# A change to a kernel

A Trainium2 kernel in raw Bass. Each change is traced through the code before it is run; then its result is given, and at the end why.

## The inputs

From the reference program:

~~~python
D_MODEL = 1024
BATCH = 1
SEQ = 512
DEPTH = 2
MEM_LEN = 256
EPS = 1e-6
N_EVEN = (DEPTH + 1) // 2
N_ODD = DEPTH // 2
HEAD_DIM = 64
SWA_Q_HEADS = (D_MODEL // 2) // HEAD_DIM
SWA_KV_HEADS = SWA_Q_HEADS // 4
WINDOW = 128
SWA_Q_COLS = SWA_Q_HEADS * HEAD_DIM
SWA_KV_COLS = SWA_KV_HEADS * HEAD_DIM
SWA_COLS = SWA_Q_COLS + 2 * SWA_KV_COLS
RWKV_HEADS = (D_MODEL // 2) // HEAD_DIM
RWKV_WIDTH = RWKV_HEADS * HEAD_DIM
RWKV_DECAY_RANK = 64
RWKV_A_RANK = 64
RWKV_GATE_RANK = 128
RWKV_COLS = 3 * RWKV_WIDTH + RWKV_DECAY_RANK + RWKV_A_RANK + RWKV_GATE_RANK
RWKV_LN_EPS = 64e-5
EVEN_IN_COLS = SWA_COLS + RWKV_COLS
EVEN_MIX_WIDTH = SWA_Q_COLS + RWKV_WIDTH
GLA_HEADS = 4
GLA_KEY_WIDTH = D_MODEL // 2
GLA_VAL_WIDTH = D_MODEL
GLA_DK = GLA_KEY_WIDTH // GLA_HEADS
GLA_DV = GLA_VAL_WIDTH // GLA_HEADS
GLA_GATE_RANK = 16
GLA_GATE_NORM = 16.0
GLA_CHUNK = 64
ODD_IN_COLS = 2 * GLA_KEY_WIDTH + 2 * GLA_VAL_WIDTH + GLA_GATE_RANK
XA_HEADS = 4
XA_HEAD_DIM = 128
~~~

The reference program's inputs, by name, type and shape:

~~~text
x: float32 [1, 512, 1024]
mem: float32 [1, 256, 1024]
norm_mix: float32 [2, 1024]
norm_xattn: float32 [2, 1024]
norm_moe: float32 [2, 1024]
norm_final: float32 [1024]
ev_w_in: float32 [1, 1024, 2560]
ev_sinks: float32 [1, 8]
ev_mu: float32 [1, 1792]
ev_w0: float32 [1, 512]
ev_w2: float32 [1, 64, 512]
ev_a0: float32 [1, 512]
ev_a2: float32 [1, 64, 512]
ev_g2: float32 [1, 128, 512]
ev_k_k: float32 [1, 512]
ev_k_a: float32 [1, 512]
ev_r_k: float32 [1, 8, 64]
ev_lnx_w: float32 [1, 512]
ev_lnx_b: float32 [1, 512]
ev_w_out: float32 [1, 1024, 1024]
od_w_in: float32 [1, 1024, 3088]
od_gate_up: float32 [1, 16, 512]
od_gate_b: float32 [1, 512]
od_onorm: float32 [1, 256]
od_w_out: float32 [1, 1024, 1024]
mem_norm: float32 [1024]
mem_wk: float32 [1024, 512]
mem_wv: float32 [1024, 512]
xa_wq: float32 [2, 1024, 512]
xa_wo: float32 [2, 512, 1024]
moe_w_group: float32 [2, 1024, 4]
moe_b_group: float32 [2, 4]
moe_w_expert: float32 [2, 1024, 32]
moe_b_expert: float32 [2, 32]
moe_w1: float32 [2, 32, 1024, 512]
moe_w3: float32 [2, 32, 1024, 512]
moe_w2: float32 [2, 32, 512, 1024]
~~~

## The kernel

This version passes the check below. Parts that the changes do not touch are left out, as marked.

~~~python
from contextlib import ExitStack
import concourse.bass as bass
from concourse import mybir
from concourse.alu_op_type import AluOpType as ALU
F32 = mybir.dt.float32
I32 = mybir.dt.int32
U32 = mybir.dt.uint32
ACT = mybir.ActivationFunctionType
AX = mybir.AxisListType
P = 128
SEQ, D, MEM = 512, 1024, 256
KD = D // P
TT = SEQ // P
MT = MEM // P
HD = 64
CH = 128
NCH = SEQ // CH
LEVELS = 7
SQUARE = 5
EPS = 1e-6
GN_EPS = 64e-5
DECAY = 0.6065306597126334
GATE_NORM = 16.0
NEG = -1e30
NG, NE, NX = 4, 8, 32
NR = NG + NX
BLK = 64
NBLK = 52
NPAIR = NBLK // 2
MIN_TRIPS, MAX_TRIPS = 2 * SEQ // BLK // 2, (2 * SEQ // BLK + NX) // 2
EXPERT = (3, 0)
FF = 512
SUM_BANKS = (0, 1, 5, 7)
PARAMS = {}
NPAR = 0
# ... lines 36 to 40 left out
LOADS = [("ev_kvx", 0), ("ev_q", 2), ("ev_k", 1), ("ev_r", 2), ("ev_v", 0), ("ev_o0", 1), ("ev_o1", 2),
# ... lines 42 to 45 left out
DMAS_OF = {"ev_q": 16, "ev_kvx": 2, "ev_o0": 3, "ev_o1": 3}
DONE = {"ev_kvx": ("proj_done", 8), "ev_q": ("proj_done", 6), "ev_k": ("proj_done", 12), "ev_r": ("ck_y", NCH),
# ... lines 48 to 52 left out
PLAN_V = 5
SCORES_AT, TURN_AT, PV_AT, SUM_AT = (1, 6, 12, 18), (5, 11, 17, 22), (6, 12, 18, 23), (8, 11)
LORA_BANK = (2, 3, 4, 5, 6, 7, 2, 3)
SCORES = [(1, 0), (1, 1), (0, 0), (0, 1)]
TURN_BANK = (0, 2, 3, 1)
def use_of(name):
    slot, loaded, former = dict(LOADS)[name], 0, None
    for n, sl in LOADS:
        if sl == slot:
            loaded += 16 * DMAS_OF.get(n, 1)
            if n == name:
                return slot, loaded, former
            former = DONE[n]
class Steps:
    def __init__(self, eng, sem):
        self.eng, self.sem, self.n, self.base = eng, sem, 0, 0
    def did(self, ins):
        ins.then_inc(self.sem, 1)
        self.n += 1
    def settle(self):
        self.eng.wait_ge(self.sem, self.base + self.n)
    def then(self, ins):
        self.did(ins)
        self.settle()
    def enter(self, i, per):
        self.outer, self.per = self.base + self.n, per
        self.base, self.n = i * per + self.outer, 0
    def leave(self, trips):
        assert self.n == self.per, (self.n, self.per)
        self.base, self.n = 0, self.outer + trips * self.per
def halves(ap, l):
    blocks = ap.rearrange("p (b h w) -> p b h w", h=2, w=1 << l)
    return blocks[:, :, 0, :], blocks[:, :, 1, :]
def trunk(nc, a, hrows, out):
    with ExitStack() as ctx:
        KB = 1024
        cursor = [16512]
        def sb(name, shape, dt=F32, at=None):
            size = 4
            for n in shape[1:]:
                size *= n
            if at is None:
                at = cursor[0]
                cursor[0] += -(-size // 32) * 32
            return nc.alloc_sbuf_tensor_at(name, shape, dt, offset=at, align_bytes=4)
        XT = sb("XT", [P, KD, SEQ])
        HT_AT = cursor[0]
        HT = sb("HT", [P, KD, SEQ])
        RING = cursor[0]
        W = [sb(f"W{i}", [P, 4096]) for i in range(6)]
        W8 = [w[:, :].rearrange("p (k n) -> p k n", k=8) for w in W]
        W4 = [w[:, :].rearrange("p (k n) -> p k n", k=4) for w in W]
        WORK = cursor[0]
# ... lines 106 to 119 left out
        def col(name, k):
            c = PARAMS[name][0] + k
            return par[:, c:c + 1]
# ... lines 123 to 131 left out
        SO = sb("SO", [P, 4, SEQ], at=WORK + 48 * KB)
# ... lines 133 to 140 left out
        sp = sb("sp", [P, 8, 2 * P], at=S3 + 16 * KB)
        spT = sb("spT", [P, 16 * P], at=S3 + 24 * KB)
        AR = sb("AR", [P, 4, 2, CH], at=S3)
        BT = sb("BT", [P, 4, CH], at=S3 + 4 * KB)
        KT = sb("KT", [P, 4, CH], at=S3 + 6 * KB)
        TOK = sb("TOK", [P, 4, 512], at=S3 + 8 * KB)
        MA = [sb(f"MA{b}", [P, 4, 2, 2, CH], at=(S3 + 16 * KB, RING + 32 * KB)[b]) for b in range(2)]
        MK = sb("MK", [P, 4, 2, 2, CH], at=S3 + 24 * KB)
        XI = [sb(f"XI{r}", [P, 4, CH], at=S3 + (32 + 8 * r) * KB) for r in range(2)]
        XJ = [sb(f"XJ{r}", [P, 4, CH], at=S3 + (34 + 8 * r) * KB) for r in range(2)]
        TL = [sb(f"TL{r}", [P, 4, CH], at=S3 + (36 + 8 * r) * KB) for r in range(2)]
        UL = [sb(f"UL{r}", [P, 4, CH], at=S3 + (38 + 8 * r) * KB) for r in range(2)]
        AKV = sb("AKV", [P, 512], at=HT_AT)
        WT = sb("WT", [P, 4, CH], at=HT_AT + 2 * KB)
        Us = sb("Us", [P, 4, 2, HD], at=HT_AT + 4 * KB)
        CS = sb("CS", [P, 4, CH], at=HT_AT + 6 * KB)
# ... lines 157 to 161 left out
        VC = sb("VC", [P, 4, CH], at=WORK + 68 * KB)
        Ep = sb("Ep", [P, 4, CH], at=WORK + 70 * KB)
        Epp = Dp
        KN = sb("KN", [P, 4, SEQ], at=S3 + 32 * KB)
# ... lines 166 to 169 left out
        RH = sb("RH", [P, 4, CH], at=WORK + 56 * KB)
# ... lines 171 to 262 left out
        ysb = sb("ysb", [P, D], at=M3 + 8 * KB)
        hs = [sb(f"hs{b}", [P, FF], at=M3 + 12 * KB + 2 * KB * b) for b in range(2)]
        sl = [sb(f"sl{b}", [P, 4, BLK], at=M3 + 16 * KB + KB * b) for b in range(2)]
        act_ = [sb(f"act{b}", [P, 4, BLK], at=M3 + 18 * KB + KB * b) for b in range(2)]
        spread = sb("spread", [P, SEQ], at=M3 + 20 * KB)
        osb = sb("osb", [P, TT, D], at=WORK)
        ps = ctx.enter_context(nc.psum_tensor("ps", [P, 8, 512], F32))
        s = {n: ctx.enter_context(nc.semaphore(n)) for n in (
            "v_step", "a_step", "g_step",
            "ident_in", "consts", "par_in", "par_turned", "par_ready", "x_in", "x_turned", "lora_in",
            "xt_ready", "sq_ready", "sum_ready", "rstd_ready", "h_ready", "proj_done", "proj_taken", "res_done",
            "sm_scored", "sm_max", "sm_exp", "sm_norm", "sm_turned", "sm_pt", "sm_pv", "sm_out",
            "shifted", "lora_done", "lora_taken", "kk_max", "pre_a", "pre_p", "post_v", "post_a", "post_p",
            "ck_scan", "ck_mid", "ck_cs", "ck_rh", "ck_sn", "ck_exp", "ck_el", "ck_vc", "ck_turned", "ck_tok", "ck_mat", "ck_masked", "ck_kmat", "ck_kraw", "ck_kmask", "ck_y", "ck_y_in", "ck_s",
            "iv_tl", "iv_tr", "iv_u", "iv_ul", "iv_v", "iv_x", "akv_done", "akv_in", "wt_done", "wt_in", "u_done", "u_in",
            "g_cs", "g_exp", "g_scaled", "g_copied", "g_turned", "g_tok", "g_mat", "g_masked", "g_y", "g_sq", "g_sum", "g_ln", "g_rs",
            "g_added", "g_state", "g_half", "g_out",
            "mem_in", "mem_turned", "gup_in",
            "wr_in", "plan_v", "plan_a", "plan_p", "plan_g", "first_in", "slots_in", "h_turned", "h_taken", "h_stored",
            "xg_turned", "xgT_in", "hh_done", "hs_in", "hs_turned", "sl_in", "act_in", "y_done", "y_in",
            "xg_in", "spread_in", "added", "add_in", "gb_step", "go",
            "f_turned", "f_taken", "out_stored")}
        w_loaded = [ctx.enter_context(nc.semaphore(f"w_loaded{i}")) for i in range(3)]
        w13_in, w2_in = ([ctx.enter_context(nc.semaphore(f"{n}{b}")) for b in range(2)] for n in ("w13_in", "w2_in"))
        block = ctx.enter_context(nc.Block())
        @block.sync
        def _(sp):
            sources = {
                "ev_kvx": [(W8[0][:, :, 0:256], a["ev_w_in"][0][:, 512:768]), (W8[0][:, :, 256:512], a["ev_w_in"][0][:, 2304:2560])],
                "ev_r": [(W8[2], a["ev_w_in"][0][:, 768:1280])],
                "ev_k": [(W8[1], a["ev_w_in"][0][:, 1280:1792])],
                "ev_v": [(W8[0], a["ev_w_in"][0][:, 1792:2304])],
                "xk": [(W8[0], a["mem_wk"])], "xv": [(W8[1], a["mem_wv"])],
                "xq0": [(W8[2], a["xa_wq"][0])], "xq1": [(W8[0], a["xa_wq"][1])],
                "xo0": [(W4[0], a["xa_wo"][0])], "xo1": [(W4[1], a["xa_wo"][1])],
                "od_q": [(W8[0], a["od_w_in"][0][:, 0:512])], "od_k": [(W8[1], a["od_w_in"][0][:, 512:1024])],
                "od_v0": [(W8[2], a["od_w_in"][0][:, 1024:1536])], "od_v1": [(W8[0], a["od_w_in"][0][:, 1536:2048])],
                "od_gd": [(W8[1][:, :, 0:16], a["od_w_in"][0][:, 2048:2064])],
                "od_og0": [(W8[2], a["od_w_in"][0][:, 2064:2576])], "od_og1": [(W8[0], a["od_w_in"][0][:, 2576:3088])],
                "od_o0": [(W8[1], a["od_w_out"][0][:, 0:512])], "od_o1": [(W8[2], a["od_w_out"][0][:, 512:1024])],
            }
            sources["ev_q"] = [(W8[2].rearrange("p k (j g d) -> p k j g d", j=4, g=2)[:, k, :, g, :],
                                a["ev_w_in"][0][k * P:k * P + P, 256 * g:256 * g + 256].rearrange("p (j d) -> p j d", j=4))
                               for k in range(KD) for g in range(2)]
            for h, name in enumerate(("ev_o0", "ev_o1")):
                w = a["ev_w_out"][0][:, 512 * h:512 * h + 512]
                dst = W8[dict(LOADS)[name]]
                sources[name] = [(dst[0:64, 0:4, :], w[0:256, :].rearrange("(j d) n -> d j n", d=HD)),
                                 (dst[64:128, 0:4, :], w[256:512, :].rearrange("(j d) n -> d j n", d=HD)),
                                 (dst[:, 4:8, :], w[512:1024, :].rearrange("(k p) n -> p k n", p=P))]
            def load(name):
                slot, _, former = use_of(name)
                if former:
                    sp.wait_ge(s[former[0]], former[1])
                for dst, src in sources[name]:
                    if len(dst.shape) == 3 and len(src.shape) == 2:
                        src = src.rearrange("(k p) n -> p k n", p=P)
                    sp.dma_start(dst, src).then_inc(w_loaded[slot], 16)
            def up_weights(L, b, e):
                w1, w3 = (a[k][L][e][0].rearrange("(p k) n -> p k n", p=P) for k in ("moe_w1", "moe_w3"))
                sp.dma_start(W8[EXPERT[b]], w1).then_inc(w13_in[b], 16)
                sp.dma_start(W8[EXPERT[b] + 1], w3).then_inc(w13_in[b], 16)
            def down_weights(L, b, e):
                sp.dma_start(W4[EXPERT[b] + 2], a["moe_w2"][L][e][0].rearrange("(p k) n -> p k n", p=P)).then_inc(w2_in[b], 16)
            def experts(L, pairs):
                def expert(b, i):
                    e = sp.value_load(bei[0:1, bass.ds(i * 2 + b, 1)], min_val=0, max_val=NX - 1)
                    return bass.ds(e, 1)
                def up(b, i):
                    e = expert(b, i)
                    sp.wait_ge(s["hh_done"], i * 2 + (pairs * 2 + (b + L + 1)))
                    up_weights(L, b, e)
                def down(b, i):
                    e = expert(b, i)
                    sp.wait_ge(s["y_done"], i * 2 + (pairs * 2 + (b + L + 1)))
                    down_weights(L, b, e)
                sp.wait_ge(s["first_in"], L + 1)
                sp.wait_ge(s["plan_p"], 3 * L + 1)
                e = sp.value_load(bei[0:1, 1:2], min_val=0, max_val=NX - 1)
                up_weights(L, 1, bass.ds(e, 1))
                sp.wait_ge(s["xg_in"], pairs * 16 + 16 * (L + 1))
                down_weights(L, 1, bass.ds(e, 1))
                sp.wait_ge(s["plan_v"], PLAN_V * (L + 1))
                trips = sp.value_load(nit[0:1, 0:1], min_val=MIN_TRIPS, max_val=MAX_TRIPS)
                up(0, 1)
                up(1, 1)
                down(0, 1)
                with sp.Fori(2, trips) as i:
                    up(0, i)
                    down(1, i - 1)
                    up(1, i)
                    down(0, i)
                down(1, trips - 1)
                return trips
            def first_expert(L, pairs):
                sp.wait_ge(s["res_done"], 8 + 16 * L)
                up_weights(L, 0, slice(0, 1))
                down_weights(L, 0, slice(0, 1))
            for i, (name, _) in enumerate(LOADS[:LAYER0_LOADS]):
                load(name)
                if name == "xk":
                    first_expert(0, 0)
            pairs = experts(0, 0)
            sp.wait_ge(s["y_done"], pairs * 2 + 2)
            for name, _ in LOADS[LAYER0_LOADS:]:
                load(name)
# ... lines 369 to 372 left out
            for t in range(TT):
                sp.wait_ge(s["f_taken"], t + 1)
                sp.dma_start(dst[t], osb[:, t, :]).then_inc(s["out_stored"], 16)
            sp.wait_ge(s["out_stored"], 16 * TT)
        @block.gpsimd
        def _(pool):
# ... lines 379 to 385 left out
            st.then(g.memset(cst[:, 1:2], GN_EPS))
            pool.sem_inc(s["ident_in"], 1)
            st.then(g.memset(pair[:, :], 0.0))
            for r in range(2):
# ... lines 390 to 395 left out
            for l in range(LEVELS):
                h = 1 << l
                half = level[:, l, :].rearrange("p (b h w) -> p b h w", h=2, w=h)[:, :, 1, :]
                st.then(g.memset(half, 1.0))
                st.then(g.affine_select(out=half, in_=half, compare_op=ALU.is_ge, fill=0.0, base=0,
# ... lines 401 to 413 left out
                def from_middle(c, t, CS=CS, Dp=Dp):
                    pool.wait_ge(s["ck_scan"], c + 1)
                    pool.sem_inc(s["go"], 1)
                    g.tensor_tensor(CS[:, :, :], CS[:, :, :], mid.unsqueeze(2).broadcast_to([P, 4, CH]), ALU.subtract).then_inc(s["ck_mid"], 1)
                    pool.wait_ge(s["ck_mid"], c + 1)
                    pool.sem_inc(s["go"], 1)
                    g.tensor_tensor(Dp[:, :, :], CS[:, :, :], SGt[:, :, t], ALU.subtract).then_inc(s["ck_cs"], 1)
                def values(c):
                    if c:
                        pool.wait_ge(s["ck_turned"], 4 * c)
                    g.tensor_copy(VC[:, :, :], Vt[:, :, c * CH:c * CH + CH]).then_inc(s["ck_vc"], 1)
                def mask_keys(c, i):
                    q, r = SCORES[i]
                    part = MK[:, 2 * q:2 * q + 2, r, :, :].rearrange("p j x t -> p j (x t)")
                    pool.wait_ge(s["ck_kraw"], 4 * c + i + 1)
                    g.tensor_tensor(part, part, tri[:, :, :].rearrange("p x t -> p (x t)").unsqueeze(1).broadcast_to([P, 2, 2 * CH]),
                                    ALU.mult).then_inc(s["ck_kmask"], 1)
                def mask_level(c, l):
                    pool.wait_ge(s["iv_u"], c * (2 * LEVELS - 2) + 2 * (l - 1))
                    g.tensor_tensor(TL[1][:, :, :], MA[c % 2][:, :, 1, 0, :],
                                    level[:, l, :].unsqueeze(1).broadcast_to([P, 4, CH]), ALU.mult).then_inc(s["iv_tr"], 1)
# ... lines 435 to 465 left out
            def odd():
# ... lines 467 to 469 left out
                def copy(c):
                    pool.wait_ge(s["g_added"], c + 1)
                    g.tensor_copy(gkc[c % 2][:, :, :], gk[:, :, c * CH:c * CH + CH])
                    g.tensor_copy(gvc[c % 2][:, :], gv[:, c, :]).then_inc(s["g_copied"], 1)
# ... lines 474 to 484 left out
            def moe(L, pairs):
# ... lines 486 to 488 left out
                g.iota(tokid[:, :], pattern=[[P, TT]], base=1, channel_multiplier=1,
                       allow_small_or_imprecise_dtypes=True).then_inc(s["plan_g"], 1)
                def gather(column):
                    st2.then(g.tensor_copy(idc[:, :], column))
                    pool.sem_inc(s["go"], 1)
                    g.indirect_dma_start(out=xg[:, :], out_offset=None, in_=hrows[:, :],
                                         in_offset=bass.IndirectOffsetOnAxis(ap=idc[:, :], axis=0),
                                         bounds_check=SEQ - 1, oob_is_err=False).then_inc(s["xg_in"], 16)
                st.then(g.memset(xg[:, :], 0.0))
                st2 = Steps(pool, s["gb_step"])
                st2.base = pairs + L
                pool.wait_ge(s["slots_in"], L + 1)
                pool.wait_ge(s["h_stored"], 16 * TT * (L + 1))
                gather(idx[:, 0:1])
                pool.wait_ge(s["plan_v"], PLAN_V * (L + 1))
                trips = pool.value_load(nit[0:1, 0:1], min_val=MIN_TRIPS, max_val=MAX_TRIPS)
                with pool.Fori(0, trips) as i:
                    st2.enter(i, 1)
                    pool.wait_ge(s["xg_in"], (i + (pairs + L + 1)) * 16)
                    pool.wait_ge(s["xg_turned"], i + (pairs + L + 2))
                    gather(idx[:, bass.ds(i + 1, 1)])
                pool.wait_ge(s["xg_in"], (trips + 1 + pairs + L) * 16)
# ... lines 511 to 517 left out
        def _(act):
# ... lines 519 to 537 left out
            def norm(src, squares, width, early=False):
                for q in range(4):
                    if early:
                        act.wait_ge(s["xt_ready"], n["xt"] - 6 + 2 * q)
                    sc.activation(squares[:, 2 * q:2 * q + 2, :], src[:, 2 * q:2 * q + 2, :], ACT.Square).then_inc(s["sq_ready"], 1)
                n["norm"] += 1
                act.wait_ge(s["sum_ready"], n["norm"])
                if n["norm"] > 1:
                    act.wait_ge(s["h_ready"], 8 * (n["norm"] - 1))
                inverse_root(rs[:, 0:width], ps[:, 7, 0:width], D, 0).then_inc(s["rstd_ready"], 1)
            def inverse_root(dst, src, count, eps, sem=None, value=None):
                ins = sc.activation(dst, src, ACT.Ln, bias=cst[:, eps:eps + 1], scale=1.0 / count)
                if sem is None:
                    st.then(ins)
                else:
                    ins.then_inc(sem, 1)
                    act.wait_ge(sem, value)
                return sc.activation(dst, dst, ACT.Exp, scale=-0.5)
            def take(dst, src=None, last=True, func=ACT.Copy, **k):
                act.wait_ge(s["proj_done"], n["proj"] + 1)
                if src is None:
                    src = ps[:, n["proj"] % 2, :]
                ins = sc.activation(dst, src, func, **k)
                if last:
                    ins.then_inc(s["proj_taken"], 1)
                    n["proj"] += 1
# ... lines 564 to 566 left out
                def swa_exp(b):
                    act.wait_ge(s["sm_max"], b + 1)
                    for h in range(8):
                        sc.activation(sp[:, h, :], sp[:, h, :], ACT.Exp, bias=snm[:, h:h + 1], accum_out=sden[:, h:h + 1])
                    sc.activation(ses, ses, ACT.Exp).then_inc(s["sm_exp"], 1)
                def swa_pt(b):
                    act.wait_ge(s["sm_turned"], b + 1)
                    sc.activation(spT[:, :].rearrange("p (b n) -> p b n", b=4), ps[:, 4:8, :], ACT.Copy).then_inc(s["sm_pt"], 1)
                def swa_out(b):
                    act.wait_ge(s["sm_pv"], b + 1)
                    sc.activation(SO[:, :, b * P:b * P + P], ps[:, 2, :].rearrange("p (j q) -> p j q", j=4), ACT.Copy).then_inc(s["sm_out"], 1)
                tiles = [X2[:, 0, :], X2[:, 1, :]] + [t[:, j, :] for t in (Kt, Rt, Vt) for j in range(4)]
                mus = [12, 13] + list(range(4, 8)) + list(range(4)) + list(range(8, 12))
                def tile(i):
                    take(tiles[i], func=ACT.Copy, scale=omu[:, mus[i]:mus[i] + 1], last=False)
                    if i >= 2:
                        act.wait_ge(s["shifted"], i - 1)
                    take(shf[:, i % 2, :], func=ACT.Copy, scale=col("ev_mu", mus[i]))
                def lora_tile(i):
                    j, r = i // 2, i % 2
                    act.wait_ge(s["lora_done"], i + 1)
                    sc.activation((SGt, At)[r][:, j, :], ps[:, LORA_BANK[i], :], ACT.Sigmoid,
                                  bias=col("ev_w0", 4 * r + j)).then_inc(s["lora_taken"], 1)
                def square_keys(j):
                    act.wait_ge(s["shifted"], 3 + j)
                    sc.activation(Vt[:, j, :], Kt[:, j, :], ACT.Square, scale=col("ev_k_k", j)).then_inc(s["pre_a"], 1)
                def decays(c, CS=CS, Dp=Dp, Em=Em):
                    act.wait_ge(s["ck_cs"], c + 1)
                    sc.activation(Ep[:, :, :], CS[:, :, :], ACT.Exp, scale=-DECAY)
                    sc.activation(Em[:, :, :], CS[:, :, :], ACT.Exp, scale=DECAY)
                    sc.activation(Dp[:, :, :], Dp[:, :, :], ACT.Exp, scale=-DECAY)
                    sc.activation(pc, mid, ACT.Exp, scale=-DECAY).then_inc(s["ck_exp"], 1)
# ... lines 599 to 644 left out
                def turned(c, k):
                    act.wait_ge(s["ck_turned"], 4 * c + k + 1)
                    sc.activation(TOK[:, k, :], ps[:, TURN_BANK[k], :], ACT.Copy).then_inc(s["ck_tok"], 1)
# ... lines 648 to 693 left out
                def exps(t):
                    act.wait_ge(s["sm_max"], off + t + 1)
                    for h in range(4):
                        q = 4 * (t % 2) + h
                        ins = sc.activation(xp[:, t % 2, h, :], ps[:, 4 + 2 * (t % 2) + h // 2, MEM * (h % 2):MEM * (h % 2) + MEM], ACT.Exp,
                                            bias=snm[:, q:q + 1], scale=P ** -0.5, accum_out=sden[:, q:q + 1])
                    ins.then_inc(s["sm_exp"], 1)
# ... lines 701 to 744 left out
            def moe(L, pairs):
                for o, k, w in ((0, NG, a["moe_w_group"]), (NG, NX, a["moe_w_expert"])):
                    act.dma_start(wr[:, :, o:o + k], w[L].rearrange("(k p) n -> p k n", p=P)).then_inc(s["wr_in"], 16)
                norm(XT, HT, SEQ, early=True)
                for t in range(TT):
                    act.wait_ge(s["h_turned"], TT * L + t + 1)
                    sc.activation(hk[:, t, :].rearrange("p (k q) -> p k q", k=KD),
                                  ps[:, 2 * (t % 2):2 * (t % 2) + 2, :].rearrange("p b (q k) -> p k (b q)", k=KD), ACT.Copy).then_inc(s["h_taken"], 1)
                    act.wait_ge(s["h_taken"], TT * L + t + 1)
                    act.dma_start(hrows[t * P:t * P + P, :], hk[:, t, :]).then_inc(s["h_stored"], 16)
                act.wait_ge(s["plan_v"], PLAN_V * L + 1)
                sc.activation(gex[:, :, :], gex[:, :, :], ACT.Exp).then_inc(s["plan_a"], 1)
                act.wait_ge(s["plan_v"], PLAN_V * L + 2)
                sc.activation(ee[:, :], dv[:, :], ACT.Exp).then_inc(s["plan_a"], 1)
                act.wait_ge(s["plan_v"], PLAN_V * (L + 1))
                trips = act.value_load(nit[0:1, 0:1], min_val=MIN_TRIPS, max_val=MAX_TRIPS)
                def take_hidden(b, i):
                    act.wait_ge(s["hh_done"], i * 2 + (pairs * 2 + (b + L + 3)))
                    sc.activation(hs[b][:, :].rearrange("p (k q) -> p k q", k=4), ps[:, 2 + b, :].rearrange("p (q k) -> p k q", k=4), ACT.Copy).then_inc(s["hs_in"], 1)
                def gate_hidden(b, i):
                    act.wait_ge(s["hs_turned"], i * 2 + (pairs * 2 + (b + 1)))
                    sc.activation(sl[b][:, :, :], ps[:, 4, :].rearrange("p (f c) -> p f c", f=4)[:, :, 0:BLK], ACT.Silu).then_inc(s["sl_in"], 1)
                def take_y(b, i):
                    act.wait_ge(s["y_done"], i * 2 + (pairs * 2 + (b + L + 3)))
                    for h in range(2):
                        ins = sc.activation(ysb[64 * b:64 * b + 64, 512 * h:512 * h + 512], ps[64 * h:64 * h + 64, 6, :], ACT.Copy)
                    ins.then_inc(s["y_in"], 1)
                def pair_of_blocks(i, first=False):
                    take_hidden(0, i)
                    if not first:
                        take_y(1, i - 1)
                    gate_hidden(0, i)
                    take_hidden(1, i)
                    gate_hidden(1, i)
                    take_y(0, i)
# ... lines 780 to 783 left out
                n["xt"] += 8
                return trips
            even()
            cross(0)
            pairs = moe(0, 0)
            odd()
            cross(1)
            moe(1, pairs)
            norm(XT, HT, SEQ, early=True)
            for t in range(TT):
                act.wait_ge(s["f_turned"], t + 1)
                sc.activation(osb[:, t, :].rearrange("p (b n) -> p b n", b=2), ps[:, 2 * (t % 2):2 * (t % 2) + 2, :], ACT.Copy).then_inc(s["f_taken"], 1)
        @block.tensor
        def _(pe):
            te = nc.tensor
            n = {"proj": 0, "norm": 0, "xt": 8}
            def mm(o, l, r, first=True, last=True):
                return te.matmul(o, l, r, start=first, stop=last)
            for name, first in (("hh_done", 1), ("y_done", 1), ("xg_turned", 1), ("g_added", 2), ("added", 8)):
                pe.sem_inc(s[name], first)
            pe.wait_ge(s["ident_in"], 1)
            pe.wait_ge(s["x_in"], 16)
            for k in range(KD):
                for t in range(TT):
                    ins = te.transpose(ps[:, k, t * P:t * P + P], xin[:, t, k * P:k * P + P], ident[:, :])
                ins.then_inc(s["x_turned"], 1)
            def norm(dst, width):
                pe.wait_ge(s["xt_ready"], n["xt"])
                if n["norm"]:
                    pe.wait_ge(s["rstd_ready"], n["norm"])
                for q in range(4):
                    pe.wait_ge(s["sq_ready"], 4 * n["norm"] + q + 1)
                    for k in (2 * q, 2 * q + 1):
                        ins = mm(ps[:, 7, 0:width], ones[:, :], dst[:, k, :], k == 0, k == KD - 1)
                ins.then_inc(s["sum_ready"], 1)
                n["norm"] += 1
            def normed(k):
                pe.wait_ge(s["h_ready"], 8 * (n["norm"] - 1) + k + 1)
            def project(o, pairs, first=False):
                if n["proj"] >= 2:
                    pe.wait_ge(s["proj_taken"], n["proj"] - 1)
                for k, (l, r) in enumerate(pairs):
                    if first:
                        normed(k)
                    ins = mm(o, l, r, k == 0, k == len(pairs) - 1)
                n["proj"] += 1
                ins.then_inc(s["proj_done"], 1)
            def bank():
                return ps[:, n["proj"] % 2, :]
            def weights(name):
                slot, loaded, _ = use_of(name)
                pe.wait_ge(w_loaded[slot], loaded)
                return slot
            def residual(tiles_of, count):
                for mt in range(KD):
                    if mt >= 2:
                        pe.wait_ge(s["xt_ready"], n["xt"] + mt - 1)
                    pairs = tiles_of(mt)
                    for k, (l, r) in enumerate(pairs):
                        ins = mm(ps[:, 2 + mt % 2, :], l, r, k == 0, k == len(pairs) - 1)
                    ins.then_inc(s["res_done"], 1)
                n["xt"] += 8
            def even():
# ... lines 847 to 856 left out
                def lora_tile(i):
                    j, r = i // 2, i % 2
                    q = slice(64 * r, 64 * r + 64)
                    if i >= 6:
                        pe.wait_ge(s["lora_taken"], i - 5)
                    mm(ps[:, LORA_BANK[i], :], lora[q, 0, j * P:j * P + P], X2[q, 0, :]).then_inc(s["lora_done"], 1)
# ... lines 863 to 882 left out
                def scores(b):
                    pe.wait_ge(s["proj_taken"], 8)
                    if b:
                        pe.wait_ge(s["sm_pt"], b)
                    else:
                        pe.wait_ge(s["lora_taken"], 8)
                    for j in range(4):
                        for g in range(2):
                            r = slice(64 * g, 64 * g + 64)
                            ins = mm(ps[:, 4 + 2 * g + j // 2, 256 * (j % 2):256 * (j % 2) + 256],
                                     sqT[r, j, b * P:b * P + P], skT[r, b * P:b * P + 2 * P])
                    ins.then_inc(s["sm_scored"], 1)
                def turn(b):
                    pe.wait_ge(s["sm_norm"], b + 1)
                    for i in range(16):
                        ins = te.transpose(ps[:, 4 + i // 4, P * (i % 4):P * (i % 4) + P], sp[:, i // 2, P * (i % 2):P * (i % 2) + P], ident[:, :])
                    ins.then_inc(s["sm_turned"], 1)
# ... lines 900 to 912 left out
                def sum_keys(j):
                    if j % 2:
                        pe.wait_ge(s["sm_out"], 1)
                    if j >= 2:
                        pe.wait_ge(s["kk_max"], j - 1)
                    pe.wait_ge(s["pre_a"], 3 + j)
                    mm(ps[:, 3 - j % 2, :], pair[:, :], Vt[:, j, :]).then_inc(s["pre_p"], 1)
                def attend(half):
                    if half in SCORES_AT:
                        scores(SCORES_AT.index(half))
# ... lines 923 to 944 left out
                def part(o, l, r, first):
                    return te.matmul(o, l, r, start=first, stop=False, skip_group_check=True)
                def score(lt, q, sem):
                    for j in (2 * q, 2 * q + 1):
                        for r in range(2):
                            rr = slice(64 * r, 64 * r + 64)
                            ins = mm(ps[:, 4 + 2 * q + r, 256 * (j % 2):256 * (j % 2) + 256], lt[rr, j, :],
                                     AR[rr, j, :, :].rearrange("p x t -> p (x t)"))
                            if j == 2 * q + 1:
                                ins.then_inc(s[sem], 1)
                def score_beta(c):
                    pe.wait_ge(s["ck_el"], c + 1)
                    score(BT, 1, "ck_mat")
                    if c:
                        pe.wait_ge(s["iv_x"], c * (2 * LEVELS))
                    score(BT, 0, "ck_mat")
                def score_keys(c):
                    pe.wait_ge(s["ck_masked"], 4 * c + 4)
                    score(KT, 1, "ck_kmat")
                    score(KT, 0, "ck_kmat")
                def turn_chunk(c, k):
                    src = (AR[:, :, 0, :], BT[:, :, :], KT[:, :, :], VC[:, :, :])[k]
                    for j in range(4):
                        ins = te.transpose(ps[:, TURN_BANK[k], j * P:j * P + P], src[:, j, :], ident[:, :])
                    ins.then_inc(s["ck_turned"], 1)
                def open_chunk(c):
                    turn_chunk(c, 0)
                    turn_chunk(c, 1)
                    pe.wait_ge(s["ck_y_in"], c + 1)
                    turn_chunk(c, 2)
                    score_keys(c)
                    pe.wait_ge(s["ck_vc"], c + 1)
                    pe.wait_ge(s["ck_sn"], c + 1)
                    turn_chunk(c, 3)
# ... lines 979 to 1088 left out
                def scores(t):
                    if t >= 2:
                        pe.wait_ge(s["sm_exp"], off + t - 1)
                    for h in range(4):
                        ins = mm(ps[:, 4 + 2 * (t % 2) + h // 2, MEM * (h % 2):MEM * (h % 2) + MEM], xq[:, h, t * P:t * P + P], mkT[:, h, :])
                    ins.then_inc(s["sm_scored"], 1)
# ... lines 1095 to 1112 left out
            def odd():
# ... lines 1114 to 1135 left out
                with pe.Fori(0, NCH // 2) as i:
                    for b in range(2):
# ... lines 1138 to 1154 left out
                        for h in range(4):
                            ins = mm(ps[:, 4 + h // 2, 256 * (h % 2):256 * (h % 2) + 256], gkt[:, h * P:h * P + P], gvc[b][:, 256 * h:256 * h + 256])
                        ins.then_inc(s["g_added"], 1)
                        pe.wait_ge(s["g_sq"], c * 2 + 2)
                        for h in range(4):
# ... lines 1160 to 1165 left out
            def moe(L, pairs):
                norm(HT, SEQ)
                pe.wait_ge(s["wr_in"], 32 * (L + 1))
                for t in range(TT):
                    for k in range(KD):
                        if t == 0:
                            normed(k)
                        ins = mm(ps[:, 4, 64 * t:64 * t + NR], HT[:, k, t * P:t * P + P], wr[:, k, :], k == 0, k == KD - 1)
                ins.then_inc(s["plan_p"], 1)
                for t in range(TT):
                    if t >= 2:
                        pe.wait_ge(s["h_taken"], TT * L + t - 1)
                    for k in range(KD):
                        ins = te.transpose(ps[:, 2 * (t % 2) + k // 4, P * (k % 4):P * (k % 4) + P], HT[:, k, t * P:t * P + P], ident[:, :])
                    ins.then_inc(s["h_turned"], 1)
                pe.wait_ge(s["plan_v"], PLAN_V * L + 3)
                for t in range(TT):
                    for u in range(t + 1):
                        mm(ps[:, 5, NX * t:NX * t + NX], (tri[:, 0, :] if u == t else ones[:, :]), msk[:, u, :], u == 0, u == t)
                for u in range(TT):
                    ins = mm(ps[:, 5, P:P + NX], ones[:, :], msk[:, u, :], u == 0, u == TT - 1)
                ins.then_inc(s["plan_p"], 1)
                pe.wait_ge(s["plan_v"], PLAN_V * L + 4)
                for v, table in enumerate((bhot, bgate)):
                    for b in range(2):
                        for i in range(8):
                            ins = mm(ps[64 * b:64 * b + 64, 6, 32 * v:32 * v + NPAIR], rhot[:, i, :],
                                     table[:, i, :].rearrange("p (n b) -> p b n", b=2)[:, b, :], i == 0, i == 7)
                ins.then_inc(s["plan_p"], 1)
                pe.wait_ge(s["plan_p"], 3 * (L + 1))
                pe.sem_inc(s["hh_done"], 1)
                pe.sem_inc(s["y_done"], 1)
                pe.wait_ge(s["plan_v"], PLAN_V * (L + 1))
                trips = pe.value_load(nit[0:1, 0:1], min_val=MIN_TRIPS, max_val=MAX_TRIPS)
                def turn_rows(arrived):
                    pe.wait_ge(s["xg_in"], arrived)
                    for k in range(KD):
                        ins = te.transpose(ps[:, k // 4, P * (k % 4):P * (k % 4) + P], xg[:, k * P:k * P + P], ident[:, :])
                    ins.then_inc(s["xg_turned"], 1)
                def add_pair(free):
                    for k in range(KD):
                        free(k)
                        ins = mm(ps[:, SUM_BANKS[k % 4], :], ysb[:, k * P:k * P + P], spread[:, :])
                        ins.then_inc(s["added"], 1)
                def up(b, i):
                    if b == 0:
                        pe.wait_ge(s["xgT_in"], i + (pairs + (L + 1)))
                    pe.wait_ge(w13_in[b], (i + 1) * 32 + pairs * 32)
                    for k in range(KD):
                        x = xgT[:, k, BLK * b:BLK * b + BLK]
                        mm(ps[0:64, 2 + b, :], x, W8[EXPERT[b]][:, k, :], k == 0, k == KD - 1)
                        ins = mm(ps[64:128, 2 + b, :], x, W8[EXPERT[b] + 1][:, k, :], k == 0, k == KD - 1)
                    ins.then_inc(s["hh_done"], 1)
                def turn_hidden(b, i):
                    k0 = i * 2 + (pairs * 2 + b)
                    pe.wait_ge(s["hs_in"], k0 + 1)
                    if b:
                        pe.wait_ge(s["act_in"], k0)
                    for f in range(4):
                        ins = te.transpose(ps[:, 4, f * P:f * P + P], hs[b][:, f * P:f * P + P], ident[:, :])
                    ins.then_inc(s["hs_turned"], 1)
                def down(b, i):
                    k0 = i * 2 + (pairs * 2 + b)
                    pe.wait_ge(s["act_in"], k0 + 1)
                    pe.wait_ge(w2_in[b], (i + 1) * 16 + pairs * 16)
                    pe.wait_ge(s["y_in"], k0 + 1)
                    for f in range(4):
                        for h in range(2):
                            ins = mm(ps[64 * h:64 * h + 64, 6, :], act_[b][:, f, :], W4[EXPERT[b] + 2][:, f, 512 * h:512 * h + 512],
                                     f == 0, f == 3)
                    ins.then_inc(s["y_done"], 1)
                def pair_of_blocks(i, first=False):
                    up(0, i)
# ... lines 1239 to 1257 left out
                pe.wait_ge(s["add_in"], (trips + pairs) * 8 + 2)
                pe.sem_inc(s["go"], 1)
                def taken(k):
                    if k >= 4:
                        pe.wait_ge(s["xt_ready"], n["xt"] + k - 3)
# ... lines 1263 to 1282 left out
        def _(dve):
# ... lines 1284 to 1286 left out
            def bcast(ap, shape):
                return ap.broadcast_to(shape)
# ... lines 1289 to 1297 left out
            def norm(src, dst, width, gain, first):
                n["norm"] += 1
                dve.wait_ge(s["rstd_ready"], n["norm"])
                for k in range(KD):
                    ve.scalar_tensor_tensor(dst[:, k, :], src[:, k, :], col(gain, first + k), rs[:, 0:width], ALU.mult, ALU.mult).then_inc(s["h_ready"], 1)
            def residual():
                for mt in range(KD):
                    dve.wait_ge(s["res_done"], n["res"] + mt + 1)
                    ve.tensor_tensor(XT[:, mt, :], ps[:, 2 + mt % 2, :], XT[:, mt, :], ALU.add).then_inc(s["xt_ready"], 1)
                n["res"] += 8
            n["res"] = 0
            def even():
                dve.wait_ge(s["par_ready"], 1)
                norm(XT, HT, SEQ, "norm_mix", 0)
                def begin_softmax(b):
                    dve.wait_ge(s["sm_scored"], b + 1)
                    dve.wait_ge(s["sm_turned"], b)
                    st.then(ve.scalar_tensor_tensor(sp[:, :, :], ps[:, 4:8, :].rearrange("p b (h k) -> p (b h) k", h=2), HD ** -0.5,
                                                    bcast(smask[:, min(b, 1), :].unsqueeze(1), [P, 8, 2 * P]), ALU.mult, ALU.add))
                    st.then(ve.tensor_reduce(smx, sp[:, :, :], AX.X, ALU.max))
                    st.then(ve.tensor_tensor(smx, smx, bc[:, 0:8], ALU.max))
                    ve.tensor_scalar(snm, smx, -1.0, None, ALU.mult)
                    ve.tensor_tensor(ses, bc[:, 0:8], smx, ALU.subtract).then_inc(s["sm_max"], 1)
                def end_softmax(b):
                    dve.wait_ge(s["sm_exp"], b + 1)
                    st.then(ve.tensor_tensor(sden, sden, ses, ALU.add))
                    st.then(ve.reciprocal(srec, sden))
                    ve.tensor_tensor(sp[:, :, :], sp[:, :, :], bcast(srec.unsqueeze(2), [P, 8, 2 * P]), ALU.mult).then_inc(s["sm_norm"], 1)
                tiles = [X2[:, 0, :], X2[:, 1, :]] + [t[:, j, :] for t in (Kt, Rt, Vt) for j in range(4)]
                def shift(i):
                    dst = tiles[i]
                    dve.wait_ge(s["proj_taken"], i + 1 if i < 2 else i + 7)
                    ve.tensor_tensor(dst[:, 1:SEQ], dst[:, 1:SEQ], shf[:, i % 2, 0:SEQ - 1], ALU.add).then_inc(s["shifted"], 1)
                def cumulate(t, CS=CS):
                    for j in range(4):
                        ins = ve.tensor_tensor_scan(CS[:, j, :], ones[:, :], SGt[:, j, t], 0.0, ALU.mult, ALU.add)
                    st.then(ins)
                    ve.tensor_copy(mid.unsqueeze(2), CS[:, :, CH // 2 - 1:CH // 2]).then_inc(s["ck_scan"], 1)
                def raw_keys(j):
                    dve.wait_ge(s["shifted"], 3 + j)
                    return ve.tensor_scalar(KKt[:, j, :], Kt[:, j, :], col("ev_k_k", j), None, ALU.mult)
                def bound_sum(j):
                    dve.wait_ge(s["pre_p"], j + 1)
                    ve.tensor_scalar(KN[:, j, :], ps[:, 3 - j % 2, :], 1e-24, None, ALU.max).then_inc(s["kk_max"], 1)
# ... lines 1342 to 1387 left out
                def flat(x):
                    return x[:, :, :].rearrange("p j t -> p (j t)")
                def masked(dst, c, r, l):
                    return ve.tensor_tensor(dst[:, :, :], MA[c % 2][:, :, r, 0, :], bcast(level[:, l, :].unsqueeze(1), [P, 4, CH]), ALU.mult)
# ... lines 1392 to 1465 left out
                def find_max(t):
                    q, p = slice(4 * (t % 2), 4 * (t % 2) + 4), 4 + 2 * (t % 2)
                    dve.wait_ge(s["sm_scored"], off + t + 1)
                    st.then(ve.tensor_reduce(smx[:, q], ps[:, p:p + 2, :].rearrange("p b (h k) -> p (b h) k", h=2), AX.X, ALU.max))
                    ve.tensor_scalar(snm[:, q], smx[:, q], -(P ** -0.5), None, ALU.mult).then_inc(s["sm_max"], 1)
# ... lines 1471 to 1479 left out
            def odd():
# ... lines 1481 to 1504 left out
                with dve.Fori(0, NCH) as c:
                    st.enter(c, 1)
                    dve.wait_ge(s["g_mat"], c + 1)
                    ve.tensor_tensor(gat[:, :, :], ps[:, 1, :].rearrange("p (h t) -> p h t", h=4),
                                     bcast(tri[:, 1, :].unsqueeze(1), [P, 4, CH]), ALU.mult).then_inc(s["g_masked"], 1)
                    dve.wait_ge(s["g_added"], c + 3)
                    st.then(ve.tensor_tensor(gsn[:, :, :], ps[:, 4:6, :].rearrange("p b (h v) -> p (b h) v", h=2), gsn[:, :, :], ALU.add))
                    ve.tensor_tensor(gsn[:, :, :], gsn[:, :, :], bcast(gnext[:, :, bass.ds(c, 1)], [P, 4, 256]), ALU.mult).then_inc(s["g_state"], 1)
                    st.leave(NCH)
                residual()
            def moe(L, pairs):
                norm(XT, HT, SEQ, "norm_moe", 8 * L)
                dve.wait_ge(s["plan_g"], L + 1)
                dve.wait_ge(s["plan_p"], 3 * L + 1)
                o = 8 + NR * L
                st.then(ve.memset(glp[:, :, :], NEG))
# ... lines 1521 to 1528 left out
                st.then(ins)
                ve.tensor_tensor(gex[:, :, :], lg[:, :, 0:NG], bcast(g8[:, :, 0:1], [P, TT, NG]), ALU.subtract).then_inc(s["plan_v"], 1)
                st.then(ve.tensor_copy(gidx[:, :].unsqueeze(2), gi8[:, :, 0:1]))
                st.then(ve.tensor_tensor(ogh[:, :, :], bcast(io[:, 0:NG].unsqueeze(1), [P, TT, NG]),
# ... lines 1533 to 1543 left out
                st.then(ins)
                ve.tensor_tensor(dv[:, :].unsqueeze(2), e8[:, :, 1:2], e8[:, :, 0:1], ALU.subtract).then_inc(s["plan_v"], 1)
                st.then(ve.tensor_copy(eid[:, :, :], ei8[:, :, 0:2]))
                st.then(ve.scalar_tensor_tensor(eid[:, :, :], bcast(gidx[:, :].unsqueeze(2), [P, TT, 2]), float(NE), eid[:, :, :], ALU.mult, ALU.add))
                st.then(ve.tensor_tensor(oh[:, :, :, :].rearrange("p t c e -> p (t c) e"), bcast(io[:, 0:NX].unsqueeze(1), [P, 8, NX]),
                                         bcast(eid[:, :, :].rearrange("p t c -> p (t c)").unsqueeze(2), [P, 8, NX]), ALU.is_equal))
                ve.tensor_tensor(msk[:, :, :], oh[:, :, 0, :], oh[:, :, 1, :], ALU.add).then_inc(s["plan_v"], 1)
                dve.wait_ge(s["plan_p"], 3 * L + 2)
                ve.tensor_copy(rk[:, :, :], ps[:, 5, 0:P].rearrange("p (t e) -> p t e", t=TT))
                st.then(ve.tensor_copy(cn[:, :], ps[:, 5, P:P + NX]))
# ... lines 1554 to 1559 left out
                def experts_of(lo, hi):
                    ce = cmp[:, 0:(hi - lo) * NX].rearrange("p (b e) -> p b e", e=NX)
                    st.then(ve.tensor_tensor(ce, bcast(pend[:, :].unsqueeze(1), [P, hi - lo, NX]),
                                             bcast(io[:, lo:hi].unsqueeze(2), [P, hi - lo, NX]), ALU.is_le))
                    st.then(ve.tensor_reduce(bef[:, lo:hi], ce, AX.X, ALU.add))
                    st.then(ve.tensor_scalar(bef[:, lo:hi], bef[:, lo:hi], float(NX - 1), None, ALU.min))
                    st.then(ve.tensor_copy(bei[:, lo:hi], bef[:, lo:hi]))
                experts_of(0, 2)
                dve.sem_inc(s["first_in"], 1)
# ... lines 1569 to 1583 left out
                st.then(ve.tensor_tensor(bhot[:, :, :], bcast(io[:, 0:NBLK].unsqueeze(1), [P, 8, NBLK]), bcast(blk[:, :].unsqueeze(2), [P, 8, NBLK]), ALU.is_equal))
                dve.wait_ge(s["plan_a"], 2 * L + 2)
                st.then(ve.tensor_reduce(pg[:, :], gex[:, :, :], AX.X, ALU.add))
                st.then(ve.tensor_scalar(dv[:, :], ee[:, :], 1.0, None, ALU.add))
# ... lines 1588 to 1591 left out
                for t in range(TT):
                    ins = ve.tensor_scalar(bhot[:, 2 * t:2 * t + 2, :], bhot[:, 2 * t:2 * t + 2, :], tokid[:, t:t + 1], None, ALU.mult)
                ins.then_inc(s["plan_v"], 1)
                dve.wait_ge(s["plan_p"], 3 * L + 3)
                st.then(ve.tensor_copy(slot_gate[:, :], ps[:, 6, 32:32 + NPAIR]))
                st.then(ve.tensor_scalar(idx[:, :], ps[:, 6, 0:NPAIR], -1.0, None, ALU.add))
                ve.tensor_copy(slot_tok[:, :], idx[:, :]).then_inc(s["slots_in"], 1)
                experts_of(2, NBLK)
                st.then(ve.tensor_scalar(cmp[:, 0:NBLK // 2], io[:, 0:NBLK // 2], 2.0, pend[:, NX - 1:NX], ALU.mult, ALU.is_lt))
                st.then(ve.tensor_reduce(nitf[:, 0:1], cmp[:, 0:NBLK // 2], AX.X, ALU.add))
                ve.tensor_copy(nit[:, 0:1], nitf[:, 0:1]).then_inc(s["plan_v"], 1)
                dve.wait_ge(s["plan_v"], PLAN_V * (L + 1))
                trips = dve.value_load(nit[0:1, 0:1], min_val=MIN_TRIPS, max_val=MAX_TRIPS)
                def take_rows(turned):
                    dve.wait_ge(s["xg_turned"], turned)
                    ve.tensor_copy(xgT[:, :, :], ps[:, 0:2, :].rearrange("p b (k c) -> p (b k) c", k=4)).then_inc(s["xgT_in"], 1)
                take_rows(pairs + (L + 2))
                def gated(b, i):
                    dve.wait_ge(s["sl_in"], i * 2 + (pairs * 2 + (b + 1)))
                    ve.tensor_tensor(act_[b][:, :, :], ps[:, 4, :].rearrange("p (f c) -> p f c", f=4)[:, :, BLK:2 * BLK],
                                     sl[b][:, :, :], ALU.mult).then_inc(s["act_in"], 1)
                def pair_of_blocks(i, first=False):
                    gated(0, i)
                    if not first:
                        for k in range(KD):
                            dve.wait_ge(s["added"], i * 8 + (pairs * 8 + (k + 1)))
                            ve.tensor_tensor(XT[:, k, :], ps[:, SUM_BANKS[k % 4], :], XT[:, k, :], ALU.add).then_inc(s["add_in"], 1)
                    at = slice(0, 1) if first else bass.ds(i, 1)
                    ve.tensor_scalar(spread[:, :], io[:, :], slot_tok[:, at], slot_gate[:, at],
                                     ALU.is_equal, ALU.mult).then_inc(s["spread_in"], 1)
                    take_rows(i + (pairs + (L + 3)))
                    gated(1, i)
# ... lines 1624 to 1627 left out
                for k in range(KD):
                    dve.wait_ge(s["added"], (trips + pairs) * 8 + (k + 1))
                    ve.tensor_tensor(XT[:, k, :], ps[:, SUM_BANKS[k % 4], :], XT[:, k, :], ALU.add).then_inc(s["xt_ready"], 1)
                dve.sem_inc(s["add_in"], 8)
# ... lines 1632 to 1639 left out
_INS = ["x", "mem", "norm_mix", "norm_xattn", "norm_moe", "norm_final", "ev_w_in", "ev_sinks", "ev_mu", "ev_w0", "ev_w2",
# ... lines 1641 to 1643 left out
def kernel(**inputs):
# ... lines 1645 to 1650 left out
    for name in _INS:
        arr = _np.ascontiguousarray(inputs[name])
        arrays[f"in_{name}"] = arr
        args[name] = nc.dram_tensor(f"in_{name}", arr.shape, _mybir.dt.from_np(arr.dtype), kind="ExternalInput").ap()
    hrows = nc.dram_tensor("hrows", (SEQ, D), F32, kind="Internal").ap()
    out = nc.dram_tensor("out_0", (1, SEQ, D), F32, kind="ExternalOutput").ap()
# ... lines 1657 to 1660 left out
~~~

## The check

Each version is built for the chip and then run in the instruction-level simulator with its race detector on. The run must end, and the outputs must be finite and agree with the reference within bounds. A version can fail by a data race, a semaphore race, a deadlock, NaN or inf, wrong values, a read of memory that it has not written, or a refusal by the build. The simulator fills memory that was never written with NaN and refuses most reads of bytes that still belong to an earlier tile.

## Change 1, to the kernel above

~~~diff
--- before.py
+++ after.py
@@ -278,7 +278,7 @@
             "g_cs", "g_exp", "g_scaled", "g_copied", "g_turned", "g_tok", "g_mat", "g_masked", "g_y", "g_sq", "g_sum", "g_ln", "g_rs",
             "g_added", "g_state", "g_half", "g_out",
             "mem_in", "mem_turned", "gup_in",
-            "wr_in", "plan_v", "plan_a", "plan_p", "plan_g", "first_in", "slots_in", "h_turned", "h_taken", "h_stored",
+            "hh_half", "wr_in", "plan_v", "plan_a", "plan_p", "plan_g", "first_in", "slots_in", "h_turned", "h_taken", "h_stored",
             "xg_turned", "xgT_in", "hh_done", "hs_in", "hs_turned", "sl_in", "act_in", "y_done", "y_in",
             "xg_in", "spread_in", "added", "add_in", "gb_step", "go",
             "f_turned", "f_taken", "out_stored")}
@@ -318,10 +318,14 @@
                     if len(dst.shape) == 3 and len(src.shape) == 2:
                         src = src.rearrange("(k p) n -> p k n", p=P)
                     sp.dma_start(dst, src).then_inc(w_loaded[slot], 16)
+            def up_half(L, b, e, half):
+                k4 = slice(4 * half, 4 * half + 4)
+                w1, w3 = (a[k][L][e][0].rearrange("(p k) n -> p k n", p=P) for k in ("moe_w1", "moe_w3"))
+                sp.dma_start(W8[EXPERT[b]][:, k4, :], w1[:, k4, :]).then_inc(w13_in[b], 16)
+                sp.dma_start(W8[EXPERT[b] + 1][:, k4, :], w3[:, k4, :]).then_inc(w13_in[b], 16)
             def up_weights(L, b, e):
-                w1, w3 = (a[k][L][e][0].rearrange("(p k) n -> p k n", p=P) for k in ("moe_w1", "moe_w3"))
-                sp.dma_start(W8[EXPERT[b]], w1).then_inc(w13_in[b], 16)
-                sp.dma_start(W8[EXPERT[b] + 1], w3).then_inc(w13_in[b], 16)
+                up_half(L, b, e, 0)
+                up_half(L, b, e, 1)
             def down_weights(L, b, e):
                 sp.dma_start(W4[EXPERT[b] + 2], a["moe_w2"][L][e][0].rearrange("(p k) n -> p k n", p=P)).then_inc(w2_in[b], 16)
             def experts(L, pairs):
@@ -330,8 +334,10 @@
                     return bass.ds(e, 1)
                 def up(b, i):
                     e = expert(b, i)
+                    sp.wait_ge(s["hh_half"], i * 2 + (pairs * 2 + (b + L + 1)))
+                    up_half(L, b, e, 0)
                     sp.wait_ge(s["hh_done"], i * 2 + (pairs * 2 + (b + L + 1)))
-                    up_weights(L, b, e)
+                    up_half(L, b, e, 1)
                 def down(b, i):
                     e = expert(b, i)
                     sp.wait_ge(s["y_done"], i * 2 + (pairs * 2 + (b + L + 1)))
@@ -799,7 +805,7 @@
             n = {"proj": 0, "norm": 0, "xt": 8}
             def mm(o, l, r, first=True, last=True):
                 return te.matmul(o, l, r, start=first, stop=last)
-            for name, first in (("hh_done", 1), ("y_done", 1), ("xg_turned", 1), ("g_added", 2), ("added", 8)):
+            for name, first in (("hh_done", 1), ("hh_half", 1), ("y_done", 1), ("xg_turned", 1), ("g_added", 2), ("added", 8)):
                 pe.sem_inc(s[name], first)
             pe.wait_ge(s["ident_in"], 1)
             pe.wait_ge(s["x_in"], 16)
@@ -1194,6 +1200,7 @@
                 ins.then_inc(s["plan_p"], 1)
                 pe.wait_ge(s["plan_p"], 3 * (L + 1))
                 pe.sem_inc(s["hh_done"], 1)
+                pe.sem_inc(s["hh_half"], 1)
                 pe.sem_inc(s["y_done"], 1)
                 pe.wait_ge(s["plan_v"], PLAN_V * (L + 1))
                 trips = pe.value_load(nit[0:1, 0:1], min_val=MIN_TRIPS, max_val=MAX_TRIPS)
@@ -1210,8 +1217,11 @@
                 def up(b, i):
                     if b == 0:
                         pe.wait_ge(s["xgT_in"], i + (pairs + (L + 1)))
-                    pe.wait_ge(w13_in[b], (i + 1) * 32 + pairs * 32)
+                    pe.wait_ge(w13_in[b], i * 64 + (pairs * 64 + 32))
                     for k in range(KD):
+                        if k == 4:
+                            ins.then_inc(s["hh_half"], 1)
+                            pe.wait_ge(w13_in[b], (i + 1) * 64 + pairs * 64)
                         x = xgT[:, k, BLK * b:BLK * b + BLK]
                         mm(ps[0:64, 2 + b, :], x, W8[EXPERT[b]][:, k, :], k == 0, k == KD - 1)
                         ins = mm(ps[64:128, 2 + b, :], x, W8[EXPERT[b] + 1][:, k, :], k == 0, k == KD - 1)
~~~

### Trace

1. The hunks in order.
 - The semaphore list gains "hh_half".
 - `up_half` is new on the sync engine. It moves four of the eight k-slices of w1 and w3 into `W8[EXPERT[b]]` and `W8[EXPERT[b] + 1]`, two DMAs, each adding 16 to `w13_in[b]`. `up_weights` now calls it twice.
 - `up(b, i)` in `experts` waits on "hh_half", loads half 0, waits on "hh_done", and loads half 1.
 - The tensor engine starts "hh_half" at 1.
 - The tensor engine adds 1 to "hh_half" at each moe entry.
 - PE's `up` waits for `i * 64 + (pairs * 64 + 32)`. At k == 4 it attaches an increment of "hh_half" to the last matmul of k = 3, then waits for `(i + 1) * 64 + pairs * 64`.

2. Operands and shapes. `W8[w][:, k4, :]` is [128, 4, 512], with 8 KiB contiguous per partition. The source `w1[:, k4, :]` comes from "(p k) n -> p k n" with p = 128, k = 8, and is also [128, 4, 512]. Partitions sit in dim 0 on the SBUF side. With `e` as `bass.ds(e, 1)` the indexing `a[k][L][e][0]` is the old one, sliced once more on k. Half 0 covers k 0..3 and half 1 covers k 4..7, so the eight slices are all written, by disjoint DMAs. No SBUF is added, and one more semaphore joins the list.

3. Do the "hh_half" counts line up? For L = 0, pairs = 0: 1 at the start and 1 from `pe.sem_inc(s["hh_half"], 1)` make 2. PE's up(0,0) makes 3 after k = 3, and up(1,0) makes 4. Sync's up(0,1) waits for 1*2 + 0 + (0 + 0 + 1) = 3, and up(1,1) waits for 4. For trip i = 5, up(0,5) waits for 11, which is 2 plus nine halves: blocks (0,0) to (0,4) are the 1st, 3rd, ..., 9th. The count agrees. For L = 1, 2*pairs + 2 + 1 stands after the moe entry; the wait for up(0,1) is 2 + 2*pairs + 2 = 2*pairs + 4, the first half of the new layer. This agrees too.

4. Does "hh_half" really mean half 0 is free? The increment is on `ins`, the matmul into `ps[64:128, 2 + b, :]` at k = 3. The Trainium skill's TensorE page states that matmuls start and complete in program order, so its completion covers every read of slices 0..3 of both weights. Overwriting half 0 then does not touch slices 4..7. The write-after-read side closes. The instruction carries no other printed increment, since "hh_done" goes on the k = 7 matmul.

5. Does the `sem_inc` at moe entry race with matmul increments? It follows `pe.wait_ge(s["plan_p"], 3 * (L + 1))`, whose last increment is on a matmul issued after the earlier layer's expert matmuls. In-order completion puts those first. Closed.

6. Could the split hang? PE's up(b,i) needs half 0 of trip i, which needs half of up(b,i-1), then half 1, which needs "hh_done" of up(b,i-1). Both come from an earlier PE call. Sync issues up(0,i), down(1,i-1), up(1,i), down(0,i) in the same order as before, with each wait no later than the former one. `ins` is bound before k == 4. The rest of `pair_of_blocks` is left out, but the printed waits form no cycle.

7. What does the wait for half 0 prove? First trip, b = 0: sync's `first_expert` calls `up_weights(L, 0, slice(0, 1))`, which now issues four DMAs back to back on `w13_in[0]`: w1 half 0, w3 half 0, w1 half 1, w3 half 1. No wait separates them. The total is 64. PE waits for 0*64 + 0 + 32 = 32 and then reads slices 0..3 of both. Can 32 be reached without both half-0 transfers landed? Each DMA covers 128 partitions, so it spreads over 16 SDMA engines, each posting +1. The DMA page of the Trainium skill says that when two DMAs in flight share one semaphore, a wait can pass on the later one's early completions, and that completion is not FIFO per issuing engine. An engine that runs ahead can post for half 1 while another still owes half 0: for instance 12 + 12 from half 0 and 4 + 4 from half 1 make 32. The same holds for b = 1, through `up_weights(L, 1, bass.ds(e, 1))`.

8. Did the passing code have this shape? Its wait was `(i + 1) * 32 + pairs * 32`, the full total of everything issued: two DMAs, 32, with the next pair issued only after "hh_done", or "y_done" at the change of layer, proved that the wait had passed. So no wait had a partial sum. Waiting for a full sum of several DMAs is sound; 32 out of 64 outstanding is not.

9. Does any later ordering save the middle trips? In `up(b, i)`, half 0 is issued after "hh_half", and half 1 after "hh_done" of the same earlier block. "hh_done" comes from PE's four remaining slices of the earlier block and does not depend on half 0 of trip i having landed. Half 1 can therefore be issued while half 0 is in flight. PE's wait for i*64 + pairs*64 + 32 can again be met by mixed increments; i = 1, pairs = 0 gives 96, with 128 the issued total. The second wait, 128, is the full sum for trips 0 and 1.

10. Could the fault show up as something else? If 32 is met early, matmuls read bytes that a DMA is still writing, a data race on W8 with wrong values possible. The cause is that different increments can satisfy one wait, and this is present from the first expert block, before any result. Whether actual timing yields wrong numbers depends on completion order; the detector judges ordering.

11. Weighing. Counts, shapes, PSUM groups and write-after-read order hold. The faulty place is the partial wait on `w13_in[b]`, met first at PE's up(0,0) in layer 0 and repeated for every block. The forecast is a report of a semaphore race on `w13_in`, with the data race on the weights as its companion.

Verdict before the run: it fails with a semaphore race (chance of passing: 6 in 100).

### Result

The version failed with a semaphore race.

~~~text
SemaphoreRace: PE (I-4073) waits for semaphore $219 w13_in1 >= 32, which can be met by SP (I-271) (incremented it to 16), SP (I-272) (incremented it to 32) and also by SP (I-277) (incremented it to 48), SP (I-278) (incremented it to 64): on hardware the wait may pass after either.
~~~

## Trying a fix

Step 7 found it, including b = 1: PE's wait for 32 on `w13_in1` counts I-271 and I-272 (to 16, 32), but I-277 and I-278 (to 48, 64) can supply increments too. A repair needs one semaphore per half, so both waits count full sums.

~~~diff
--- before.py
+++ after.py
@@ -284,5 +284,5 @@
             "f_turned", "f_taken", "out_stored")}
         w_loaded = [ctx.enter_context(nc.semaphore(f"w_loaded{i}")) for i in range(3)]
-        w13_in, w2_in = ([ctx.enter_context(nc.semaphore(f"{n}{b}")) for b in range(2)] for n in ("w13_in", "w2_in"))
+        w13_in, w13_late, w2_in = ([ctx.enter_context(nc.semaphore(f"{n}{b}")) for b in range(2)] for n in ("w13_in", "w13_late", "w2_in"))
         block = ctx.enter_context(nc.Block())
         @block.sync
@@ -322,6 +322,7 @@
                 k4 = slice(4 * half, 4 * half + 4)
                 w1, w3 = (a[k][L][e][0].rearrange("(p k) n -> p k n", p=P) for k in ("moe_w1", "moe_w3"))
-                sp.dma_start(W8[EXPERT[b]][:, k4, :], w1[:, k4, :]).then_inc(w13_in[b], 16)
-                sp.dma_start(W8[EXPERT[b] + 1][:, k4, :], w3[:, k4, :]).then_inc(w13_in[b], 16)
+                landed = (w13_in, w13_late)[half][b]
+                sp.dma_start(W8[EXPERT[b]][:, k4, :], w1[:, k4, :]).then_inc(landed, 16)
+                sp.dma_start(W8[EXPERT[b] + 1][:, k4, :], w3[:, k4, :]).then_inc(landed, 16)
             def up_weights(L, b, e):
                 up_half(L, b, e, 0)
@@ -1218,9 +1219,9 @@
                     if b == 0:
                         pe.wait_ge(s["xgT_in"], i + (pairs + (L + 1)))
-                    pe.wait_ge(w13_in[b], i * 64 + (pairs * 64 + 32))
+                    pe.wait_ge(w13_in[b], (i + 1) * 32 + pairs * 32)
                     for k in range(KD):
                         if k == 4:
                             ins.then_inc(s["hh_half"], 1)
-                            pe.wait_ge(w13_in[b], (i + 1) * 64 + pairs * 64)
+                            pe.wait_ge(w13_late[b], (i + 1) * 32 + pairs * 32)
                         x = xgT[:, k, BLK * b:BLK * b + BLK]
                         mm(ps[0:64, 2 + b, :], x, W8[EXPERT[b]][:, k, :], k == 0, k == KD - 1)
~~~

Each half of a block adds 32 to its own semaphore, and both waits ask for the full total. The next half 0 follows "hh_half" and the next half 1 follows "hh_done", each ordered after the wait it could disturb. Two more semaphores should fit below 256, since `w13_in1` is $219. The remaining risk is a fault hidden behind the first, perhaps in left-out lines; the unchanged "hh_half" counts mirror "hh_done". Chance of passing: 90 in 100.

The patched version passed the check.

The run confirms that the two-semaphore split of w13 passes the simulator's check; the patched version was not run on a chip. The patch cures the fault: each wait now takes the full sum on its own semaphore. Both halves may still be in flight, and PE may still start on half 0 before half 1 has landed, so nothing is given up but two more semaphores. One semaphore per half was not the only possible repair: waits on the sync engine that order each half after the increments of the half before it on the same semaphore would also close the race, but the two halves would then not be in flight together.

## Why change 1 failed

The deciding rule is in the DMA page of the Trainium skill: a wait on a semaphore shared by DMAs in flight can pass on the later one's early engine completions, so a wait for less than the full sum of what is outstanding proves a landing only where every increment that it does not count is ordered after that wait or after the increments that it counts. Before the change PE waited for that full sum, and the next pair was issued only after it.

A chip would be exposed too: the matmuls of k 0..3 could read stale weights. That page reports such stale reads in another program; this kernel was not run on a chip.

The trace in hindsight. Step 7 decided it, and its "12 + 12 from half 0 and 4 + 4 from half 1 make 32" recounts correctly; it named b = 1 as well. Step 9's 96 against 128 also holds. Step 11's "met first at PE's up(0,0)" is not borne out: the message names the wait of `up(1, 0)`. `up(0, 0)` has the same partial wait and comes first in the code, but `first_expert` issues its four DMAs much earlier, just after the load of "xk". In left-out lines PE may first wait for a later load, whose increments land after every earlier write of their engines, so all four may be proved landed by then. That this first wait on `w13_in0` races, as steps 7 and 10 also take it, is therefore not shown. The "hh_half" counts of step 3 recount: 11 for up(0,5), and 2*pairs + 4 for L = 1. Step 6 admits its partial reliance on the left-out part of `pair_of_blocks`; the patched version keeps the same issue order and its run ended, which closes the hang doubt in the simulator. The data race that step 11 forecast as a companion report is not in the printed message, and none was reported for the patched version.

To carry over. When a load is split so that a consumer can start on its first part, check that every increment which the early wait does not count is ordered after that wait or after the increments that it counts; where neither holds, give each part its own semaphore or add the missing order.
